# A change to a kernel

A Trainium2 kernel in Tile. Each change is traced through the code before it is run; then its result is given, and at the end why.

## The inputs

From the reference program:

~~~python
D_MODEL = 1024
BATCH = 1
SEQ = 256
DEPTH = 2
GRID_W = 64
CTX_LEN = 256
N_SUB = 3
N_MOD = 3 * N_SUB
D_FF = 2816
FFN_RES = 0.5
NORM_EPS = 1e-6
CHUNK = 128
D_A = 768
A_GROUPS = 6
A_GROUP_DIM = D_A // A_GROUPS
D_B = D_MODEL - D_A
S5_GROUP = 16
S5_GROUPS = D_B // S5_GROUP
S5_STATE = 64
N_DIR = 2
N_HEADS = 8
N_KV_HEADS = 2
HEAD_DIM = D_MODEL // N_HEADS
Q_PER_KV = N_HEADS // N_KV_HEADS
Q_DIM = N_HEADS * HEAD_DIM
KV_DIM = N_KV_HEADS * HEAD_DIM
ROPE_AXIS_DIM = HEAD_DIM // 2
ROPE_HALF = ROPE_AXIS_DIM // 2
ROPE_THETA = 10000.0
Q_BLOCK = 128
N_EVEN = (DEPTH + 1) // 2
N_ODD = DEPTH // 2
kernel_name = "hybrid_sgu_s5_gqa_prefix_dit_block"
~~~

The reference program's inputs, by name, type and shape:

~~~text
x: float32 [1, 256, 1024]
c: float32 [1, 1024]
ctx: float32 [1, 256, 1024]
c_ctx: float32 [1024]
w_mod: float32 [2, 1024, 9216]
b_mod: float32 [2, 9216]
norm_pre: float32 [2, 3, 1024]
norm_post: float32 [2, 3, 1024]
ffn_w_in: float32 [2, 2, 1024, 5632]
ffn_w_out: float32 [2, 2, 2816, 1024]
ab_w_in: float32 [1, 1024, 1792]
ab_w_out: float32 [1, 1024, 1024]
sgu_norm_g: float32 [1, 768]
sgu_w: float32 [1, 6, 128, 128]
sgu_b: float32 [1, 6, 128]
s5_lam_re: float32 [1, 2, 16, 64]
s5_lam_im: float32 [1, 2, 16, 64]
s5_log_step: float32 [1, 2, 16]
s5_b_re: float32 [1, 2, 16, 64, 16]
s5_b_im: float32 [1, 2, 16, 64, 16]
s5_c_re: float32 [1, 2, 16, 16, 64]
s5_c_im: float32 [1, 2, 16, 16, 64]
s5_d: float32 [1, 256]
s5_glu_w: float32 [1, 256, 256]
s5_glu_b: float32 [1, 256]
attn_w_qkv: float32 [1, 1024, 1536]
attn_w_out: float32 [1, 1024, 1024]
attn_q_norm: float32 [1, 128]
attn_k_norm: float32 [1, 128]
~~~

## The kernel

This version passes the check below. Parts that the changes do not touch are left out, as marked.

~~~python
import math
from contextlib import ExitStack
import numpy as np
import concourse.bacc as bacc
import concourse.bass as bass
import concourse.tile as tile
from concourse import mybir
from concourse.bass_utils import run_bass_kernel_spmd
F32 = mybir.dt.float32
F32R = mybir.dt.float32r
I32 = mybir.dt.int32
BF = mybir.dt.bfloat16
AF = mybir.ActivationFunctionType
ALU = mybir.AluOpType
PSUM = bass.MemoryType.PSUM
MAGIC = 12582912.0
LOG2E = 1.4426950408889634
LN2_HI = 0.693359375
LN2_LO = 0.6931471805599453 - 0.693359375
TWO_PI = 2.0 * math.pi
C1 = 6.28125
C2 = float(np.float32(np.floor((TWO_PI - C1) * 2.0 ** 19) / 2.0 ** 19))
C3 = TWO_PI - C1 - C2
def rev(t):
    st = t.ap[-1][0]
    return bass.AP(tensor=t.tensor, offset=t.offset + 63 * st,
                   ap=[list(x) for x in t.ap[:-1]] + [[64 * st, 2], [-st, 64]])
def two(t):
    return t.rearrange("p (a b) -> p a b", a=2)
class S5Prep:
    def __init__(self, K, pool, dram, small, d_bc):
        self.K, self.pool, self.sm = K, pool, small
        nc = K.nc
        self.dE = dram.tile([8, 128, 512], F32, name="dE")
        self.dP = dram.tile([8, 128, 1280], F32, name="dP")
        self.bc = pool.tile([128, 8, 2, 4, 16], F32, name="s5bc")
        self.d_bc = d_bc
        self.w = pool.tile([128, 54, 16], F32, name="s5w")
        self.nw = 0
        self.n2 = pool.tile([128, 16], I32, name="s5n2")
    def new(self):
        self.nw += 1
        assert self.nw <= 54
        return self.w[:, self.nw - 1, :]
    def exp(self, dst, x):
        nc = self.K.nc
        V = self.K.nc.vector
# ... lines 48 to 62 left out
    def sincos(self, s, c, a):
        V = self.K.nc.vector
# ... lines 65 to 86 left out
    def cmul(self, ore, oim, are, aim, bre, bim):
        V = self.K.nc.vector
        m = self.nw
        t, u = self.new(), self.new()
        V.tensor_tensor(t, are, bre, op=ALU.mult)
        V.tensor_tensor(u, aim, bim, op=ALU.mult)
        V.tensor_tensor(t, t, u, op=ALU.subtract)
        V.tensor_tensor(u, are, bim, op=ALU.mult)
        V.tensor_tensor(oim, aim, bre, op=ALU.mult)
        V.tensor_tensor(oim, oim, u, op=ALU.add)
        V.tensor_copy(ore, t)
        self.nw = m
    def unit(self, re, im):
        V = self.K.nc.vector
        m = self.nw
        t, u = self.new(), self.new()
        V.tensor_tensor(t, re, re, op=ALU.mult)
        V.tensor_tensor(u, im, im, op=ALU.mult)
        V.tensor_tensor(t, t, u, op=ALU.add)
        V.tensor_scalar(t, t, -0.5, 1.5, op0=ALU.mult, op1=ALU.add)
        V.tensor_tensor(re, re, t, op=ALU.mult)
        self.last = V.tensor_tensor(im, im, t, op=ALU.mult).ins
        self.nw = m
    def angles(self):
        V = self.K.nc.vector
# ... lines 112 to 123 left out
    def phasors(self):
        self.steps = [self.ph]
        for k in range(1, 7):
            br, bi = self.new(), self.new()
            self.cmul(br, bi, *self.steps[k - 1], *self.steps[k - 1])
            self.unit(br, bi)
            self.steps.append((br, bi))
    def small(self, r4):
        V = self.K.nc.vector
# ... lines 133 to 140 left out
        LP = pool.tile([128, 2, 8, 2, 5], F32, name="s5lp")
        P = [(self.new(), self.new()) for _ in range(5)]
# ... lines 143 to 148 left out
        def put(dst, src, i):
            for d in range(2):
                V.tensor_copy(dst[:, :, d, i[d]], src[:, d * 8:d * 8 + 8])
# ... lines 152 to 168 left out
        WP = pool.tile([128, 2, 8, 2, 4], F32, name="s5wp")
# ... lines 170 to 175 left out
    def table(self, d, q0, pool):
        G = self.K.nc.gpsimd
        E = self.E = pool.tile([128, 4, 2, 128], F32, name="s5E", tag="s5big", bufs=1)
        G.memset(E[:, :, 0, 0:1], 1.0)
        G.memset(E[:, :, 1, 0:1], 0.0)
        tmp = pool.tile([128, 2, 4, 64], F32, name="s5Et", tag="s5mid", bufs=1)
# ... lines 182 to 193 left out
    def table_out(self, d, q0):
        self.K.nc.sync.dma_start(self.dE[q0:q0 + 4, :, d * 256:(d + 1) * 256].rearrange("q p x -> p q x"),
                                 self.E.rearrange("p q r s -> p q (r s)"))
    def load(self):
        self.K.nc.sync.dma_start(self.bc.rearrange("p a b c d -> p (a b c d)"), self.d_bc)
    def zero(self, pool):
        self.bd = pool.tile([128, 2, 2, 4, 2, 16], F32, name="s5bd", tag="s5mid", bufs=1)
        self.cz = pool.tile([128, 2, 512], F32, name="s5cz", tag="s5big", bufs=1)
        self.K.nc.gpsimd.memset(self.bd.rearrange("p a b c d e -> p (a b c d e)"), 0.0)
        self.K.nc.gpsimd.memset(self.cz.rearrange("p a b -> p (a b)"), 0.0)
    def pair(self, q, pool):
        K = self.K
        nc = K.nc
        V = nc.vector
        bd, cz = self.bd, self.cz
        B = [self.bc[:, q, :, k, :] for k in range(4)]
        tb = pool.tile([128, 4, 2, 4, 16], F32, name="s5tb")
        tc_ = pool.tile([128, 4, 2, 5, 16], F32, name="s5tc")
        def prod(out, coef, mat, n):
            V.tensor_tensor(out, coef.unsqueeze(3).to_broadcast([128, 2, n, 16]),
                            mat.unsqueeze(2).to_broadcast([128, 2, n, 16]), op=ALU.mult)
# ... lines 215 to 233 left out
    def pair_pe(self, q, pool):
        K = self.K
        nc = K.nc
        V = nc.vector
        bd, cz = self.bd, self.cz
        st = pool.tile([128, 640], F32, name="s5st")
        ps = K.ps("wbt")
# ... lines 241 to 254 left out
        T = st[:, 512:640]
# ... lines 256 to 258 left out
    def pair_out(self, q):
        nc = self.K.nc
        nc.sync.dma_start(self.dP[q, :, 0:640], self.st)
        nc.sync.dma_start(self.dP[q, :, 640:1280].rearrange("p (r x) -> p r x", r=2), self.cz[:, :, 96:416])
class S5Main:
    def __init__(self, K, pool, dE, dP, r4):
        self.K, self.pool, self.dE, self.dP, self.r4 = K, pool, dE, dP, r4
        nc = K.nc
        self.u4 = pool.tile([128, 8, 128], F32, name="u4")
        self.yT = pool.tile([128, 2, 512], F32, name="s5y")
        self.H = []
        for i in range(2):
            h = pool.tile([128, 2, 2, 128], F32, name=f"s5H{i}")
            nc.gpsimd.memset(h[:, :, :, 0:1], 0.0)
            self.H.append(h)
        self.par = {}
    def load(self, q):
        nc = self.K.nc
        w = self.pool.tile([128, 512], F32, name="s5w", bufs=2)
        e = self.pool.tile([128, 2, 2, 128], F32, name="s5e", bufs=2)
        p = self.pool.tile([128, 768], F32, name="s5p", bufs=3)
        nc.sync.dma_start(w, self.dP[q, :, 0:512])
        nc.sync.dma_start(e.rearrange("p a b c -> p (a b c)"), self.dE[q])
        nc.sync.dma_start(p, self.dP[q, :, 512:1280])
        self.par[q] = (w, e, p)
    def fill(self, mt, ps, s=None):
        nc = self.K.nc
        c0, nch = (0, 128) if s is None else (64 * s, 64)
        for qq in range(4):
            for j in range(4):
                src = ps[32 * qq:32 * qq + 32].rearrange("p (c j) -> p j c", j=4)[:, j]
                dst = self.u4[32 * j:32 * j + 32, 4 * mt + qq, c0:c0 + nch]
                nc.scalar.activation(dst, src, AF.Copy)
    def states(self, q):
        K = self.K
        nc = K.nc
        V, G = nc.vector, nc.gpsimd
        w, E, _ = self.par[q]
        u = self.u4[:, q]
        ps = K.ps("s5x")
        for d in range(2):
            rhs = u if d == 0 else rev(u)
            for ri in range(2):
                i = d * 2 + ri
                o = ps[:, i * 128:(i + 1) * 128]
                nc.tensor.matmul(o if d == 0 else two(o), w[:, i * 128:(i + 1) * 128], rhs,
                                 start=True, stop=True)
        X = ps.rearrange("p (d r s) -> p d r s", d=2, r=2)
        Xr = self.pool.tile([128, 2, 2, 128], F32, name="s5X", bufs=1)
        Gs = self.pool.tile([128, 2, 2, 128], F32, name="s5G", bufs=1)
        H = self.H[q % 2]
        for d in range(2):
            P = self.pool.tile([128, 2, 2, 128], F32, name="s5P", bufs=1)
            for k in range(2):
                V.tensor_tensor(P[:, k], X[:, d], E[:, d, k].unsqueeze(1).to_broadcast([128, 2, 128]),
                                op=ALU.mult)
            V.tensor_tensor(Xr[:, d, 0], P[:, 0, 0], P[:, 1, 1], op=ALU.subtract)
            V.tensor_tensor(Xr[:, d, 1], P[:, 0, 1], P[:, 1, 0], op=ALU.add)
            r = self.r4[:, d * 8 + q:d * 8 + q + 1].to_broadcast([128, 128])
            for ri in range(2):
                V.tensor_tensor_scan(Gs[:, d, ri], r, Xr[:, d, ri], 0.0, op0=ALU.mult, op1=ALU.add)
            Q = self.pool.tile([128, 2, 2, 128], F32, name="s5Q", bufs=1)
# ... lines 321 to 323 left out
            G.tensor_tensor(H[:, d, 0, 1:128], Q[:, 0, 0, 0:127], Q[:, 1, 1, 0:127], op=ALU.add)
            G.tensor_tensor(H[:, d, 1, 1:128], Q[:, 0, 1, 0:127], Q[:, 1, 0, 0:127], op=ALU.subtract)
    def read_out(self, q):
        K = self.K
        nc = K.nc
        p = self.par.pop(q)[2]
        u = self.u4[:, q]
        H = self.H[q % 2]
        o = K.ps("s5yp")[:, 0:128]
        nc.tensor.matmul(o, p[:, 0:128], u, start=True, stop=False)
        for ri in range(2):
            c = 128 + 320 * ri
            nc.tensor.matmul(o, p[:, c + 32:c + 160], H[:, 0, ri], start=False, stop=False)
        for ri in range(2):
            c = 128 + 320 * ri
            nc.tensor.matmul(two(o), p[:, c + 160:c + 288], rev(H[:, 1, ri]), start=False, stop=(ri == 1))
        yq = self.yT[32 * (q % 4):32 * (q % 4) + 32, q // 4].rearrange("p (c j) -> p j c", j=4)
        for j in range(4):
            nc.scalar.activation(yq[:, j], o[32 * j:32 * j + 32], AF.Gelu_apprx_tanh)
def host_s5(inp):
    def g(n):
        return np.asarray(inp[n])[0]
# ... lines 346 to 350 left out
    small[:, 48:56] = np.tile(g("s5_d").reshape(8, 32), (1, 4)).T
# ... lines 352 to 357 left out
D, NT, FF = 1024, 4, 2816
NF = FF // 128
DEPTH = 2
GRID_W, ROPE_THETA = 64, 10000.0
EPS = 1e-6
CTX, LAT = 0, 1
N_FIN, N_FOUT = NF, NF // 2
CH_FFN = N_FIN + N_FOUT
CH_ABIN = 4 * CH_FFN
CH_ABOUT = CH_ABIN + 7
CH_QKV = CH_ABOUT + 4
CH_AOUT = CH_QKV + 6
N_CH = CH_AOUT + 4
C_AT = 3
NPE = 3
W_AT = (1, 3, 5)
POOL_SC = (4, 5, 6, 7)
CONV = {0: [(0, 0)], 1: [(0, 1)], 2: [(1, 0)], 3: [(1, 1)], 4: [(2, 0)], 5: [(2, 1)]}
class Kern:
    def __init__(self, tc, stack, I, out):
        self.tc, self.nc, self.I, self.out, self.stack = tc, tc.nc, I, out, stack
        self.mod_jobs = []
        self.chunks, self.order, self.next_load = {}, [], 0
        self.bank, self.held = 0, set()
    def setup(self):
        nc, tc, es, I = self.nc, self.tc, self.stack, self.I
        enter = es.enter_context
        self.per = enter(tc.tile_pool(name="per", bufs=1))
        self.wp = enter(tc.tile_pool(name="wp", bufs=2))
        self.tmp = enter(tc.tile_pool(name="tmp", bufs=2))
        self.psum = enter(tc.tile_pool(name="psum", bufs=1, space=PSUM))
        self.dram = enter(tc.tile_pool(name="dram", bufs=1, space=bass.MemoryType.DRAM))
        per = self.per
        self.x = per.tile([128, NT, D], F32, name="x")
        self.ccol = per.tile([128, 8, 2], F32, name="ccol")
        self.hhi = per.tile([128, 8, 512], F32R, name="hhi")
        self.hlo = per.tile([128, 8, 512], F32R, name="hlo")
        self.cond = per.tile([128, 2, D], F32, name="cond")
        self.cols = per.tile([128, 240], F32, name="cols")
        self.ident = per.tile([128, 128], F32, name="ident")
        self.mod = per.tile([128, DEPTH, 2, 72], F32, name="mod")
        self.A = per.tile([128, 2, 8], F32, name="A")
        self.mh = per.tile([128, 8], F32, name="mh")
        self.r4 = per.tile([128, 16], F32, name="r4")
        self.s5s = per.tile([128, 56], F32, name="s5s")
        self.junk_a = per.tile([128, 512], BF, name="junka")
        self.junk_v = per.tile([128, D], BF, name="junkv")
        nc.gpsimd.memset(self.mh, -0.5)
        self.bmod = self.cols[:, 0:144].rearrange("p (l i) -> p l i", l=DEPTH)
        self.gpre = self.cols[:, 144:192].rearrange("p (l j d) -> p l j d", l=DEPTH, j=3)
        self.gpost = self.cols[:, 192:240].rearrange("p (l j d) -> p l j d", l=DEPTH, j=3)
    def ps(self, name, hold=None):
        while self.bank in self.held:
            self.bank = (self.bank + 1) % 8
        b, self.bank = self.bank, (self.bank + 1) % 8
        if hold is not None:
            hold.add(b)
            self.held.add(b)
        return self.psum.tile([128, 512], F32, name=name, tag=f"ps{b}")
    def let(self, hold):
        self.held -= hold
    def need(self, ids):
        self.order += ids
    def load_upto(self, n, into=None, pieces=1):
        nc = self.nc
        while self.next_load < min(n, len(self.order)):
            c = self.order[self.next_load]
            raw = self.wp.tile([128, 2048], F32, name="wraw", tag="wraw", bufs=2)
            self.mark_dma = nc.sync.dma_start(raw, self.I["wts"][c]).ins
            if into:
                hi, lo = into
                raw = raw.rearrange("p (k n) -> p k n", k=8)
            else:
                hi = self.wp.tile([128, 2048], F32R, name="whi", tag="whi", bufs=3)
                lo = self.wp.tile([128, 2048], F32R, name="wlo", tag="wlo", bufs=3)
            for i in range(pieces):
                r, h, l = (z[:, i * z.shape[1] // pieces:(i + 1) * z.shape[1] // pieces] for z in (raw, hi, lo))
                nc.scalar.activation(h, r, AF.Copy)
                nc.vector.tensor_tensor(l, r, h.bitcast(F32), op=ALU.subtract)
            self.chunks[self.next_load] = (hi, lo)
            self.next_load += 1
    def chunk(self, ahead=2):
        i = self.used
        self.used += 1
        self.load_upto(i + 1 + ahead)
        return self.chunks.pop(i)
    used = 0
    def warm(self, f):
        self.nc.scalar.activation(self.junk_a[:, 0:1], self.mh[:, 0:1], f)
    def mod_queue(self, layer, idxs, streams):
        for idx in idxs:
            for dt in range(8):
                self.mod_jobs.append((layer, idx, dt, streams))
    def mods(self, n):
        with self.tc.issue_after(self.mark):
            self.mods_now(n)
    def mods_now(self, n):
        nc = self.nc
        self.mod_due += n
        while self.mod_due >= 1:
            self.mod_due -= 1
            if not self.mod_jobs:
                return
            layer, idx, dt, streams = self.mod_jobs.pop(0)
            t = self.wp.tile([128, D], F32, name="mraw", tag="mraw", bufs=2)
            nc.sync.dma_start(t, self.I["wmod"][layer, idx * 8 + dt])
            for s in streams:
                nc.vector.scalar_tensor_tensor(self.junk_v, t, 1.0, self.cond[:, s], op0=ALU.mult, op1=ALU.mult,
                                               accum_out=self.mod[:, layer, s, idx * 8 + dt:idx * 8 + dt + 1])
                if dt == 7:
                    m = self.mod[:, layer, s, idx * 8:idx * 8 + 8]
                    nc.vector.tensor_tensor(m, m, self.bmod[:, layer, idx * 8:idx * 8 + 8], op=ALU.add)
    def mods_need(self, layer, idx):
        while self.mod_jobs and self.mod_jobs[0][:2] <= (layer, idx):
            self.mod_due = 0
            self.mods_now(1)
    def scale_cols(self, layer, j, streams):
        nc = self.nc
        self.mods_need(layer, 3 * j + 1)
        for s in streams:
            nc.vector.scalar_tensor_tensor(self.A[:, s], self.mod[:, layer, s, (3 * j + 1) * 8:(3 * j + 2) * 8], 1.0,
                                           self.gpre[:, layer, j], op0=ALU.add, op1=ALU.mult)
    def gate_rows(self, layer, j, weight, streams):
# ... lines 481 to 483 left out
        for s in streams:
            col = self.tmp.tile([128, 8], F32, name="ggc")
            nc.vector.scalar_tensor_tensor(col, self.mod[:, layer, s, (3 * j + 2) * 8:(3 * j + 3) * 8], weight,
                                           self.gpost[:, layer, j], op0=ALU.mult, op1=ALU.mult)
            g = self.tmp.tile([128, D], F32, name="gg", tag="gg", bufs=2)
# ... lines 489 to 496 left out
    def rstd2(self, ss):
        self.nc.vector.scalar_tensor_tensor(ss[:, 2:3], ss[:, 0:1], EPS, ss[:, 1:2], op0=ALU.add, op1=ALU.add)
        self.nc.gpsimd.tensor_tensor(ss[:, 2:3], ss[:, 2:3], self.mh[:, 0:1], op=ALU.pow)
    def rstd(self, ms, n=1):
        nc = self.nc
        nc.gpsimd.tensor_scalar(ms, ms, EPS, None, op0=ALU.add)
        nc.gpsimd.tensor_tensor(ms, ms, self.mh[:, :n], op=ALU.pow)
    def post(self, t, y, gg, store=False):
        nc = self.nc
        ss = self.tmp.tile([128, 4], F32, name="ssy", bufs=4)
        for h in range(2):
            nc.scalar.activation(self.junk_a, y[h], AF.Square, scale=1.0 / 32.0, accum_out=ss[:, h:h + 1])
            nc.vector.tensor_tensor(y[h], y[h], gg[:, h * 512:(h + 1) * 512], op=ALU.mult)
        self.rstd2(ss)
        for h in range(2):
            sl = slice(h * 512, (h + 1) * 512)
            nc.vector.scalar_tensor_tensor(self.x[:, t, sl], y[h], ss[:, 2:3], self.x[:, t, sl],
                                           op0=ALU.mult, op1=ALU.add)
            if store:
                nc.sync.dma_start(self.out[(t - 2) * 128:(t - 1) * 128, sl], self.x[:, t, sl])
    def pre(self, t, tag="xn"):
        nc = self.nc
        ss = self.tmp.tile([128, 4], F32, name="ssx", bufs=4)
        for h in range(2):
            sq = nc.scalar.activation(self.junk_a, self.x[:, t, h * 512:(h + 1) * 512], AF.Square, scale=1.0 / 32.0,
                                      accum_out=ss[:, h:h + 1])
        self.rstd2(ss)
        xn = self.tmp.tile([128, D], F32, name="xn", tag=tag, bufs=2)
        for h in range(2):
            sl = slice(h * 512, (h + 1) * 512)
            last = nc.vector.tensor_scalar(xn[:, sl], self.x[:, t, sl], ss[:, 2:3], None, op0=ALU.mult)
        self.xn[t], self.mark_sq, self.mark_xn = xn, sq.ins, last.ins
    def pre_t(self, toks, layer, j):
        nc = self.nc
        s, nt = toks[0] // 2, len(toks)
        n = 128 * nt
        xn = [self.xn.pop(t) for t in toks]
        per = 512 // n
        for k0 in range(0, 8, per):
# ... lines 536 to 543 left out
    def h_parts(self, p, s, k, tok, layer, j, on_vector):
        nc = self.nc
        h32 = self.tmp.tile([128, 256], F32, name="h32", bufs=3)[:, :tok.stop - tok.start]
        self.mark_h = nc.scalar.activation(h32, p, AF.Identity, scale=self.A[:, s, k:k + 1],
                                           bias=self.mod[:, layer, s, 24 * j + k:24 * j + k + 1]).ins
        sl = (slice(None), k, tok)
        nc.vector.tensor_copy(self.hhi[sl], h32)
        eng = nc.vector if on_vector else nc.gpsimd
        eng.tensor_tensor(self.hlo[sl], h32, self.hhi[sl].bitcast(F32), op=ALU.subtract)
    def mm_w_stat(self, out, hi, lo, col, sl):
        nc = self.nc
        for k in range(8):
            w1, w2 = hi[:, k, col:col + 128], lo[:, k, col:col + 128]
            nc.tensor.matmul(out, w1, self.hhi[:, k, sl], start=(k == 0), stop=False)
            nc.tensor.matmul(out, w1, self.hlo[:, k, sl], start=False, stop=False)
            nc.tensor.matmul(out, w2, self.hhi[:, k, sl], start=False, stop=(k == 7))
    def mm_a_stat(self, outs, ahi, alo, whi, wlo, first, last):
        nc = self.nc
        for i, o in enumerate(outs):
            nc.tensor.matmul(o, ahi, whi[i], start=first, stop=False)
            nc.tensor.matmul(o, ahi, wlo[i], start=False, stop=False)
        for i, o in enumerate(outs):
            nc.tensor.matmul(o, alo, whi[i], start=False, stop=last)
# ... lines 567 to 570 left out
        def do(c, w, a, t, hs=(0, 1)):
            for f in range(2):
                sl = slice(t * 128 - t0, t * 128 - t0 + 128)
                halves = [[p[:, f, h * 512:(h + 1) * 512] for h in hs] for p in w]
                self.mm_a_stat([y[t][h] for h in hs], a[0][:, f, sl], a[1][:, f, sl], *halves,
                               first=(c == 0 and f == 0), last=(c == n_chunks - 1 and f == 1))
        n0 = n_chunks - tail
        held = {}
# ... lines 579 to 616 left out
        def finish(t, y):
            s = t // 2
            self.post(t, y, gg[s], nxt is None)
            if nxt and s in nxt[2]:
                self.pre(t)
                if t == 0 and nxt[:2] == (0, 1):
                    with self.tc.issue_after(self.mark_sq):
                        self.warm(AF.Gelu_apprx_tanh)
                if not both:
                    self.h_wait.append(([t], *nxt[:2]))
                elif t % 2:
                    self.h_wait.append(([t - 1, t], *nxt[:2]))
        return finish
    def h_ready(self):
        if self.h_wait:
            self.pre_t(*self.h_wait.pop(0))
    def ffn(self, layer, which, order, nxt, extra=False):
        nc, tc = self.nc, self.tc
# ... lines 635 to 638 left out
        with tc.tile_pool(name="act", bufs=1, reuse_waits="tile") as ap:
            act = ap.tile([128, NF, ntok], F32, name="act")
            def swiglu(f, g, u, sl):
                a = act[:, f, sl.start - c0:sl.stop - c0]
                nc.scalar.activation(a, g, AF.Silu)
                self.mark = nc.vector.tensor_tensor(a, u, a, op=ALU.mult).ins
            def split(f, w, sl):
                n = sl.stop - sl.start
                p = self.ps("gu")
                self.mm_w_stat(p[:, 0:n], *w, 0, sl)
                self.mm_w_stat(p[:, n:2 * n], *w, 128, sl)
                swiglu(f, p[:, 0:n], p[:, n:2 * n], sl)
            def wv(ahead=2):
                return [p.rearrange("p (k n) -> p k n", k=8) for p in self.chunk(ahead)]
            def first():
                w = [wv(0), wv(0)]
                for s in range(2):
                    if s:
                        self.h_ready()
                    for f in range(3):
                        if f == len(w):
                            w.append(wv(0))
                        split(f, w[f], slice(256 * s, 256 * s + 256))
                self.mods(3 * self.mod_rate)
            def by_token(f, w, t, a):
                p = self.ps("gu")[:, 0:256]
                tok = slice(t * 128, t * 128 + 128)
                for k in range(8):
                    self.mm_a_stat([p], self.hhi[:, k, tok], self.hlo[:, k, tok], [w[0][:, k]], [w[1][:, k]],
                                   first=(k == 0), last=(k == 7))
                nc.scalar.activation(a[:, f], p[:, 0:128], AF.Silu)
                self.mark = nc.vector.tensor_tensor(a[:, f], p[:, 128:256], a[:, f], op=ALU.mult).ins
            def by_token_t(t, a):
                p = self.ps("at")[:, 0:384]
                for f in range(3):
                    nc.tensor.transpose(p[:, f * 128:(f + 1) * 128], a[:, f], self.ident)
                tok = slice(t * 128 - c0, t * 128 - c0 + 128)
                nc.scalar.activation(act[:, 0:3, tok], p.rearrange("p (f t) -> p f t", f=3), AF.Copy)
            def first_single():
                w = [wv(0), wv(0)]
                t0 = 2 * order[0]
                a = [ap.tile([128, 3, 128], F32, name="tact", bufs=2) for _ in range(2)]
# ... lines 681 to 691 left out
            def rest(f):
                w = wv()
                sl = slice(c0, c0 + ntok)
                if both:
                    g, u = self.ps("g"), self.ps("u")
                    self.mm_w_stat(g, *w, 0, sl)
                    self.mm_w_stat(u, *w, 128, sl)
                    swiglu(f, g, u, sl)
                else:
                    split(f, w, sl)
                if not extra or f < NF - 2:
                    self.mods(self.mod_rate)
            f = 3
            if extra:
                with tc.tile_pool(name="s5v", bufs=1) as vp, ExitStack() as es:
                    prep = S5Prep(self, vp, self.dram, self.s5s, self.I["s5b"])
                    self.start(act, wv, swiglu, prep)
                    ep = es.enter_context(tc.tile_pool(name="extra", bufs=1, reuse_waits="tile"))
# ... lines 710 to 723 left out
            with tc.tile_pool(name="fb", bufs=3, reuse_waits="tile") as fb:
                ready = {}
                def parts(c):
                    return ready.pop(c) if c in ready else new_parts(c)
                def new_parts(c):
                    hi = fb.tile([128, 2, ntok], F32R, name="ahi")
                    lo = fb.tile([128, 2, ntok], F32R, name="alo")
                    src = act[:, 2 * c:2 * c + 2]
                    nc.scalar.activation(hi, src, AF.Copy)
                    nc.vector.tensor_tensor(lo, src, hi.bitcast(F32), op=ALU.subtract)
                    return hi, lo
# ... lines 735 to 745 left out
        def at(f, job, *a):
            jobs.setdefault(f, []).append((job, a))
# ... lines 748 to 757 left out
    def mixer0(self, nxt):
        nc, tc, I = self.nc, self.tc, self.I
        V = nc.vector
        with tc.tile_pool(name="m0", bufs=1, reuse_waits="tile") as mp:
            S = S5Main(self, mp, self.s5.dE, self.s5.dP, self.r4)
            uT = mp.tile([128, 6, 512], F32, name="uT")
            wsT = mp.tile([128, 6, 128], F32, name="wsT")
            bsB = mp.tile([128, 6, 128], F32, name="bsB")
            sc = mp.tile([128, 8], F32, name="sgc")
            glw = mp.tile([128, 2, 256], F32, name="glw")
# ... lines 768 to 771 left out
            def wv(ahead=2):
                return [p.rearrange("p (k n) -> p k n", k=8) for p in self.chunk(ahead)]
            def s5_in(w, s):
                p = self.ps("us5")
                for mt in range(2):
                    self.mm_w_stat(p[:, mt * 256:(mt + 1) * 256], *w, 128 * mt, slice(256 * s, 256 * s + 256))
                return p
            def fill(p, s):
                for mt in range(2):
                    S.fill(mt, p[:, mt * 256:(mt + 1) * 256], s)
            vals = {}
            def value(b, w, t):
                if b not in vals:
                    vals[b] = (mp.tile([128, NT, 256], F32, name="vh", bufs=2),
                               mp.tile([128, NT, 2, 2], F32, name="mv", bufs=2),
                               mp.tile([128, 8], F32, name="rsv", bufs=2))
# ... lines 788 to 796 left out
                for g in range(2):
                    st = mp.tile([128, 6], F32, name="bst", bufs=4)
                    V.bn_stats(st, vh[:, t, g * 128:(g + 1) * 128])
                    V.bn_aggr(mv[:, t, g], st)
            def norm(b, t):
                vh, mv, rs = vals[b]
                r = rs[:, 2 * t - 2:2 * t + 2]
                V.tensor_copy(r.rearrange("p (t g) -> p t g", g=2), mv[:, t - 1:t + 1, :, 1])
                self.rstd(r, 4)
                for i in (t - 1, t):
                    for g in range(2):
                        v = vh[:, i, g * 128:(g + 1) * 128]
                        V.tensor_scalar(v, v, mv[:, i, g, 0:1], rs[:, 2 * i + g:2 * i + g + 1],
                                        op0=ALU.subtract, op1=ALU.mult)
            def mix(b):
                vh = vals.pop(b)[0]
                for g in range(2):
                    gg = 2 * b + g
                    p = self.ps("mix")
                    for t in range(NT):
                        nc.tensor.matmul(p[:, t * 128:(t + 1) * 128], vh[:, t, g * 128:(g + 1) * 128],
                                         wsT[:, gg], start=True, stop=True)
                    V.scalar_tensor_tensor(uT[:, gg].rearrange("p (n t) -> p n t", n=NT),
                                           p.rearrange("p (n t) -> p n t", n=NT), sc[:, gg:gg + 1],
                                           bsB[:, gg].unsqueeze(1).to_broadcast([128, NT, 128]),
                                           op0=ALU.mult, op1=ALU.add)
            def gate(g, w, a):
                p = self.ps("ug")
                self.mm_w_stat(p, *w, 128 * a, slice(0, 512))
                t = mp.tile([128, 512], F32, name="ug", bufs=2)
                nc.scalar.activation(t, p, AF.Gelu_apprx_tanh)
                self.mark = V.tensor_tensor(uT[:, g], uT[:, g], t, op=ALU.mult).ins
                if g >= 4:
                    self.mods(2)
            def slot(k):
                if 2 <= k < 10:
                    S.read_out(k - 2)
                if k < 8:
                    S.states(k)
                    if k < 7:
                        S.load(k + 1)
# ... lines 838 to 874 left out
            def put(k, src):
                nc.scalar.activation(self.hhi[:, k], src, AF.Copy)
                V.tensor_tensor(self.hlo[:, k], src, self.hhi[:, k].bitcast(F32), op=ALU.subtract)
            for g in range(3):
                put(g, uT[:, g])
            for m in range(2):
# ... lines 881 to 883 left out
                yb = mp.tile([128, 512], F32, name="ug", bufs=2)
# ... lines 885 to 891 left out
    def mixer1(self, nxt):
        nc, tc, I = self.nc, self.tc, self.I
        V = nc.vector
        scale = 128 ** -0.5
        with tc.tile_pool(name="m1", bufs=1, reuse_waits="tile") as mp:
            gB = mp.tile([128, 2, 128], F32, name="gB")
            nc.sync.dma_start(gB.rearrange("p a b -> p (a b)"), I["qkg"].to_broadcast([128, 256]))
            tab = mp.tile([128, 2, 2, 2, 128], F32, name="tab")
            for i in (1, 0):
                nc.sync.dma_start(tab[:, i].rearrange("p a b c -> p (a b c)"), I["rope"])
            def tables(i):
                for t in range(2):
                    nc.gpsimd.tensor_tensor(tab[:, i, t, 0], tab[:, i, t, 0], gB[:, i], op=ALU.mult)
                    r, g = [z.rearrange("p (a h c) -> p a h c", a=2, h=2) for z in (tab[:, i, t, 1], gB[:, i])]
                    for h in range(2):
                        nc.gpsimd.tensor_tensor(r[:, :, h], r[:, :, h], g[:, :, 1 - h], op=ALU.mult)
            kT = [mp.tile([128, 2, 512], F32R, name=f"kT{i}") for i in range(2)]
            qT = [mp.tile([128, 8, 256], F32R, name=f"qT{i}") for i in range(2)]
            vv = [mp.tile([128, NT, 256], F32R, name=f"v{i}") for i in range(2)]
            def squares(ss, p, n):
                for h in range(n):
                    nc.scalar.activation(self.junk_a[:, :128], p[:, h * 128:(h + 1) * 128], AF.Square,
                                         scale=128 ** -0.5, accum_out=ss[:, h:h + 1])
            def normed(name, p, n):
                o = mp.tile([128, 4, 128], F32, name=name, tag="w2", bufs=7)[:, :n]
                ss = mp.tile([128, 4], F32, name="ssh", bufs=3)
                squares(ss, p, n)
                self.rstd(ss[:, :n], n)
                V.tensor_tensor(o, p.rearrange("p (h d) -> p h d", h=n),
                                ss[:, :n].unsqueeze(2).to_broadcast([128, n, 128]), op=ALU.mult)
                return o
            def roped(out, src, i, t, n):
                b = mp.tile([128, 4, 128], F32, name="rb", tag="w2", bufs=7)[:, :n]
                x5 = src.rearrange("p n (a h c) -> p n a h c", a=2, h=2)
                b5 = b.rearrange("p n (a h c) -> p n a h c", a=2, h=2)
                s4 = tab[:, i, t, 1].rearrange("p (a h c) -> p a h c", a=2, h=2)
                for h in range(2):
                    V.tensor_tensor(b5[:, :, :, h], x5[:, :, :, 1 - h],
                                    s4[:, :, h].unsqueeze(1).to_broadcast([128, n, 2, 32]), op=ALU.mult)
                V.tensor_tensor(out, src, tab[:, i, t, 0].unsqueeze(1).to_broadcast([128, n, 128]), op=ALU.mult)
                self.mark = V.tensor_tensor(out, out, b, op=ALU.add).ins
            hq = {2: set(), 3: set()}
            qp = {t: [self.ps("q", hq[t]), self.ps("q", hq[t])] for t in (2, 3)}
            def q_part(c, w, t):
                for f in range(2):
                    k = 2 * c + f
                    sl = slice(t * 128, t * 128 + 128)
                    self.mm_a_stat(qp[t], self.hhi[:, k, sl], self.hlo[:, k, sl],
                                   *[[p[:, f, h * 512:(h + 1) * 512] for h in range(2)] for p in w],
                                   first=(k == 0), last=(k == 7))
            def q_chunk(ahead):
                return [p.rearrange("p (f d) -> p f d", f=2) for p in self.chunk(ahead)]
            rq = mp.tile([128, 2, 8], F32, name="rq")
            qn = {}
            def q_post(t, h2):
                q = qn[t, h2] = mp.tile([128, 4, 128], F32, name="qn", tag="w2", bufs=7)
                roped(q, qp[t][h2].rearrange("p (h d) -> p h d", h=4), 0, t - 2, 4)
                squares(rq[:, t - 2, 4 * h2:4 * h2 + 4], qp[t][h2], 4)
            def q_scale(t):
                self.let(hq[t])
                self.rstd(rq[:, t - 2], 8)
                nc.gpsimd.tensor_scalar(rq[:, t - 2], rq[:, t - 2], scale, None, op0=ALU.mult)
            def q_t(t, h2):
                r = qn.pop((t, h2))
                pt = self.ps("qt")
                for h in range(4):
                    nc.tensor.transpose(pt[:, h * 128:(h + 1) * 128], r[:, h], self.ident)
                pt = pt.rearrange("p (h t) -> p h t", h=4)
                sl = (slice(None), slice(4 * h2, 4 * h2 + 4), slice((t - 2) * 128, (t - 1) * 128))
                nc.scalar.activation(qT[0][sl], pt, AF.Copy)
                V.tensor_tensor(qT[1][sl], pt, qT[0][sl].bitcast(F32), op=ALU.subtract)
            kn = {}
            def kv_mm(t):
                p = self.ps("kv")
                tok = slice(t * 128, t * 128 + 128)
                for k in range(8):
                    self.mm_a_stat([p], self.hhi[:, k, tok], self.hlo[:, k, tok], [wkv[k // 4][0][:, k % 4]],
                                   [wkv[k // 4][1][:, k % 4]], first=(k == 0), last=(k == 7))
                n = kn[t] = normed("kn", p[:, 0:256], 2)
                if t >= 2:
                    roped(n, n, 1, t - 2, 2)
                else:
                    V.tensor_tensor(n, n, gB[:, 1].unsqueeze(1).to_broadcast([128, 2, 128]), op=ALU.mult)
                nc.scalar.activation(vv[0][:, t], p[:, 256:512], AF.Copy)
                V.tensor_tensor(vv[1][:, t], p[:, 256:512], vv[0][:, t].bitcast(F32), op=ALU.subtract)
            def k_t(t):
                n = kn.pop(t)
                tok = slice(t * 128, t * 128 + 128)
                pt = self.ps("kt")
                for h in range(2):
                    nc.tensor.transpose(pt[:, h * 128:(h + 1) * 128], n[:, h], self.ident)
                pt = pt[:, 0:256].rearrange("p (h t) -> p h t", h=2)
                nc.scalar.activation(kT[0][:, :, tok], pt, AF.Copy)
                V.tensor_tensor(kT[1][:, :, tok], pt, kT[0][:, :, tok].bitcast(F32), op=ALU.subtract)
            tables(1)
            self.warm(AF.Exp)
            w = q_chunk(2)
            q_part(0, w, 2)
            q_part(0, w, 3)
            wkv = [[p.rearrange("p (k n) -> p k n", k=4) for p in self.chunk(a)] for a in (1, 1)]
            kv_mm(2)
            kv_mm(3)
            self.h_ready()
            kv_mm(0)
            k_t(2)
            k_t(3)
            kv_mm(1)
            tables(0)
            w = q_chunk(1)
            q_part(1, w, 2)
            k_t(0)
            q_part(1, w, 3)
            k_t(1)
            w = [q_chunk(1), q_chunk(0)]
            self.load_upto(self.used + 1, [z[:, :, 0:256] for z in (self.hhi, self.hlo)])
            w3 = self.chunk(0)
            q_part(2, w[0], 2)
# ... lines 1009 to 1011 left out
            q_scale(2)
            with tc.issue_after(self.mark):
                w0 = self.chunk(0)
            q_part(2, w[0], 3)
# ... lines 1016 to 1018 left out
            def scores(u):
                t = u // 4
                for i in range(2):
                    h = 2 * (u % 4) + i
                    kv = h // 4
                    p = self.ps("s")
                    q1, q2 = (z[:, h, t * 128:(t + 1) * 128] for z in qT)
                    nc.tensor.matmul(p, q1, kT[0][:, kv], start=True, stop=False)
                    nc.tensor.matmul(p, q1, kT[1][:, kv], start=False, stop=False)
                    nc.tensor.matmul(p, q2, kT[0][:, kv], start=False, stop=True)
                    mx = mp.tile([128, 4], F32, name="mx", bufs=4)
                    V.tensor_reduce(mx[:, 0:1], p, axis=mybir.AxisListType.X, op=ALU.max)
                    V.tensor_scalar(mx[:, 1:2], mx[:, 0:1], rq[:, t, h:h + 1], -1.0, op0=ALU.mult, op1=ALU.mult)
                    pr = mp.tile([128, 4, 128], F32, name="pr", tag="w2", bufs=7).rearrange("p a b -> p (a b)")
# ... lines 1033 to 1035 left out
                    dg = mp.tile([128, 128], F32, name="dg", bufs=4)
                    nc.gpsimd.tensor_scalar(dg, self.ident, mx[:, 3:4], None, op0=ALU.mult)
                    probs[u, i] = pr, dg
            def probs_t(u):
                PT = [mp.tile([128, NT, 256], F32R, name=f"PT{i}", bufs=2) for i in range(2)]
                for i in range(2):
                    pr, dg = probs.pop((u, i))
                    pt = self.ps("pt")
                    for c in range(4):
                        nc.tensor.matmul(pt[:, c * 128:(c + 1) * 128], pr[:, c * 128:(c + 1) * 128], dg,
                                         start=True, stop=True)
                    pt = pt.rearrange("p (c t) -> p c t", c=4)
                    sl = slice(i * 128, (i + 1) * 128)
                    last = (nc.scalar.activation(PT[0][:, :, sl], pt, AF.Copy).ins,
                            V.tensor_tensor(PT[1][:, :, sl], pt, PT[0][:, :, sl].bitcast(F32), op=ALU.subtract).ins)
                PTs[u] = PT
                return last
            def attend(u):
                t, h, kv = u // 4, 2 * (u % 4), u % 4 // 2
                PT = PTs.pop(u)
                o = self.ps("o")[:, 0:256]
                for c in range(4):
                    v1, v2 = (z[:, c, kv * 128:(kv + 1) * 128] for z in vv)
                    nc.tensor.matmul(o, v1, PT[0][:, c], start=(c == 0), stop=False)
                    nc.tensor.matmul(o, v1, PT[1][:, c], start=False, stop=False)
                    nc.tensor.matmul(o, v2, PT[0][:, c], start=False, stop=(c == 3))
                o = o.rearrange("p (h t) -> p h t", h=2)
                sl = (slice(None), slice(h, h + 2), slice(256 + t * 128, 384 + t * 128))
                nc.scalar.activation(self.hhi[sl], o, AF.Copy)
                V.tensor_tensor(self.hlo[sl], o, self.hhi[sl].bitcast(F32), op=ALU.subtract)
            y, hy = {}, set()
            def project(t, h, cs, wo):
                if (t, h) not in y:
                    y[t, h] = self.ps("y", hy)
                tok = slice(t * 128, t * 128 + 128)
                for c in cs:
                    for f in range(2):
                        k = 2 * c + f
                        hi, lo = (z[:, 4 * f + 2 * h:4 * f + 2 * h + 2] if c == 3 else
                                  z[:, f * 1024 + h * 512:f * 1024 + (h + 1) * 512] for z in wo[c])
                        o = y[t, h].rearrange("p (a b) -> p a b", a=2) if c == 3 else y[t, h]
                        self.mm_a_stat([o], self.hhi[:, k, tok], self.hlo[:, k, tok], [hi], [lo],
                                       first=(k == 0), last=(k == 7))
            wo = {3: w3, 0: w0}
            for i in range(10):
# ... lines 1081 to 1091 left out
                    finish = self.boundary(1, 1, 1.0, (LAT,), nxt)
                if i == 7 or i == 8:
                    project(2, i - 7, range(4), wo)
                    if i == 8:
                        finish(2, [y[2, 0], y[2, 1]])
                if i >= 3:
                    attend(i - 3)
                if 4 <= i <= 5:
                    with tc.issue_after(last[0]), tc.issue_after(last[1]):
                        self.load_upto(self.used + 1)
                    wo[i - 3] = self.chunk(0)
            attend(7)
            project(3, 0, (0, 1), wo)
            project(3, 1, (0,), wo)
            self.load_upto(self.used + 1)
            project(3, 1, (1,), wo)
            self.load_upto(self.used + 2)
            self.h_ready()
            project(3, 0, (2, 3), wo)
            project(3, 1, (2,), wo)
            self.load_upto(self.used + 3)
            project(3, 1, (3,), wo)
            with tc.issue_after(self.mark_act):
                self.warm(AF.Silu)
            finish(3, [y[3, 0], y[3, 1]])
            self.let(hy)
    def build(self):
        nc, I = self.nc, self.I
# ... lines 1120 to 1128 left out
        self.xn, self.h_wait = {}, []
        with self.tc.manual_schedule(engines={mybir.EngineType.PE, mybir.EngineType.Pool}):
            self.mod_rate = 1.2
            self.ffn(0, 0, both, (0, 1, both), extra=True)
            self.mod_rate = 1.75
            self.mixer0((0, 2, both))
# ... lines 1135 to 1138 left out
    def start(self, act, wv, swiglu, prep):
        E = mybir.EngineType
        with self.tc.tile_pool(name="start", bufs=1) as sp:
            with self.tc.manual_schedule(engines={E.DVE, E.Activation, E.SP}):
                self.start_ordered(sp, act, swiglu)
        nc = self.nc
# ... lines 1145 to 1152 left out
        self.mod_queue(1, range(5, 9), (LAT,))
        with self.tc.issue_after(prep.last):
            self.mods(3 * self.mod_rate)
    def start_ordered(self, sp, act, swiglu):
        nc, I = self.nc, self.I
        V = nc.vector
# ... lines 1159 to 1169 left out
        raw, wraw, queue = {}, [], []
        ring = [act[:, 4 + 2 * i:6 + 2 * i].rearrange("p a n -> p (a n)") for i in range(5)]
        ring += [self.wp.tile([128, D], F32, name="mraw", tag="mraw", bufs=2) for _ in range(2)]
        ring += [sp.tile([128, D], F32, name=f"mraw{i}") for i in range(2)]
# ... lines 1174 to 1177 left out
        def fetch(n):
            for _ in range(n):
                if not queue:
                    return
                kind, i = queue.pop(0)
                if kind == "w":
                    t = self.wp.tile([128, 2048], F32, name="wraw", tag="wraw", bufs=2)
                    nc.sync.dma_start(t, I["wts"][i])
                    wraw.append(t)
                else:
                    raw[i] = ring[len(raw) % len(ring)]
                    nc.sync.dma_start(raw[i], I["wsc"][i - 8] if 8 <= i < 8 + NPE else I["wmod"][0, i])
        fetch(9)
        xT = act[:, 14:22]
        hold, tp, pg = set(), {}, []
        def transposes(t, ks):
            for k in ks:
                nc.tensor.transpose(tp[k][:, t * 128:(t + 1) * 128], xn[t][:, k * 128:(k + 1) * 128], self.ident)
# ... lines 1196 to 1199 left out
        for t in range(NT):
            self.pre(t, ("xn", "gg")[t // 2])
            xn[t] = self.xn.pop(t)
            if t == C_AT:
                for i in (LAT, CTX):
# ... lines 1205 to 1207 left out
        def prod(i):
            sums[i] = sp.tile([128, D], F32, name="prod", bufs=2)
            nc.gpsimd.tensor_tensor(sums[i], raw[i], self.cond[:, LAT], op=ALU.mult)
        def accum(i):
            p = sums.pop(i)
            nc.scalar.activation(p, p, AF.Copy, accum_out=self.mod[:, 0, LAT, i:i + 1])
        def dot(i, s):
            V.scalar_tensor_tensor(self.junk_v, raw[i], 1.0, self.cond[:, s], op0=ALU.mult, op1=ALU.mult,
                                   accum_out=self.mod[:, 0, s, i:i + 1])
        def gemv(k):
            for r in range(8):
                nc.tensor.matmul(pg[k % 2][:, 2 * k:2 * k + 2], raw[8 + k][:, r * 128:(r + 1) * 128], self.ccol[:, r],
                                 start=(r == 0), stop=(r == 7))
        def evacuate(k):
            if k % 2:
                V.tensor_copy(xT[:, k], tp[k])
            else:
                nc.scalar.activation(xT[:, k], tp[k], AF.Copy)
# ... lines 1226 to 1238 left out
        def columns(k):
            for src, i in ((self.mod[:, 0, :, k], k), (pg[k % 2][:, 2 * k:2 * k + 2] if k < NPE else self.mod[:, 0, :, 8 + k], 8 + k)):
                V.tensor_tensor(self.mod[:, 0, :, i], src, self.bmod[:, 0, i:i + 1].to_broadcast([128, 2]), op=ALU.add)
            V.scalar_tensor_tensor(self.A[:, :, k], self.mod[:, 0, :, 8 + k], 1.0,
                                   self.gpre[:, 0, 0, k:k + 1].to_broadcast([128, 2]), op0=ALU.add, op1=ALU.mult)
        w = []
        def convert_hi(f, piece):
            if piece == 0:
                w.append([self.wp.tile([128, 2048], F32R, name=n, tag=n, bufs=3) for n in ("whi", "wlo")])
            sl = slice(piece * 1024, piece * 1024 + 1024)
            nc.scalar.activation(w[f][0][:, sl], wraw[f][:, sl], AF.Copy)
        def convert_lo(f, piece):
            sl = slice(piece * 1024, piece * 1024 + 1024)
            V.tensor_tensor(w[f][1][:, sl], wraw[f][:, sl], w[f][0][:, sl].bitcast(F32), op=ALU.subtract)
        def mm(f, k):
            for i, o in enumerate(acc[f]):
                w1, w2 = (z[:, k * 256 + i * 128:k * 256 + (i + 1) * 128] for z in w[f])
                nc.tensor.matmul(o, w1, self.hhi[:, k], start=(k == 0), stop=False)
                nc.tensor.matmul(o, w1, self.hlo[:, k], start=False, stop=False)
                nc.tensor.matmul(o, w2, self.hhi[:, k], start=False, stop=(k == 7))
# ... lines 1259 to 1262 left out
        for k in range(8):
            columns(k)
            for s in both:
                h32 = h32s[s] = self.tmp.tile([128, 256], F32, name="h32", bufs=3)
# ... lines 1267 to 1306 left out
def host(inp):
    f = {k: np.asarray(v) for k, v in inp.items()}
    A = np.ascontiguousarray
    wts = np.empty((N_CH, 128, 2048), np.float32)
    def put(c, w, kt, col):
        wts[c] = w[kt.start * 128:kt.stop * 128][:, col].reshape(len(kt), 128, -1).transpose(1, 0, 2).reshape(128, 2048)
# ... lines 1313 to 1351 left out
def kernel(**inputs):
    arrays = host(inputs)
    nc = bacc.Bacc("TRN2", target_bir_lowering=False, num_devices=1, dynamic_dma_scratch_size=1024)
    I = {k: nc.dram_tensor(k, v.shape, mybir.dt.from_np(v.dtype), kind="ExternalInput").ap()
         for k, v in arrays.items()}
    out = nc.dram_tensor("out", (256, D), F32, kind="ExternalOutput").ap()
    with tile.TileContext(nc) as tc, ExitStack() as stack:
        Kern(tc, stack, I, out).build()
    r = run_bass_kernel_spmd(nc, [arrays], core_ids=[0])
    return r.results[0]["out"].reshape(1, 256, D)
~~~

## The check

Each version is built for the chip and then run in the instruction-level simulator with its race detector on. The run must end, and the outputs must be finite and agree with the reference within bounds. A version can fail by a data race, a semaphore race, a deadlock, NaN or inf, wrong values, a read of memory that it has not written, or a refusal by the build. The simulator fills memory that was never written with NaN and refuses most reads of bytes that still belong to an earlier tile. Tile gives a tile its slot at its first write; tiles of one tag take their slots in the order in which the code first writes them, while other ready work may be reordered; a deadlock over slots is found when the kernel is built. The race detector takes semaphore waits and drains, with what follows from them, as order. Queue order serves between TensorE's matmuls and transposes, except in the row-tile case below; on another engine it does not order a compute instruction's write after an earlier compute instruction's read, whatever the distance. It also counts as data races, when nothing orders them, two engines on one PSUM bank and 32-partition quadrant, reads included; two matmuls from different row tiles of one tiling mode into one bank and quadrant; and two Pool instructions in which different Q7 cores both read or both write the same 16 partitions, the cores being counted from each operand's start partition. A wait on an engine's compute instruction covers its earlier compute instructions. Most reads of SBUF or PSUM bytes last written under another tensor's name are refused, padding included.

## Change 1, to the kernel above

~~~diff
--- before.py
+++ after.py
@@ -371,7 +371,7 @@
 C_AT = 3
 NPE = 3
 W_AT = (1, 3, 5)
-POOL_SC = (4, 5, 6, 7)
+POOL_SC = (3, 4, 5, 6)
 CONV = {0: [(0, 0)], 1: [(0, 1)], 2: [(1, 0)], 3: [(1, 1)], 4: [(2, 0)], 5: [(2, 1)]}
 class Kern:
     def __init__(self, tc, stack, I, out):
@@ -960,13 +960,16 @@
                 sl = (slice(None), slice(4 * h2, 4 * h2 + 4), slice((t - 2) * 128, (t - 1) * 128))
                 nc.scalar.activation(qT[0][sl], pt, AF.Copy)
                 V.tensor_tensor(qT[1][sl], pt, qT[0][sl].bitcast(F32), op=ALU.subtract)
-            kn = {}
+            kn, kp = {}, {}
             def kv_mm(t):
                 p = self.ps("kv")
                 tok = slice(t * 128, t * 128 + 128)
                 for k in range(8):
                     self.mm_a_stat([p], self.hhi[:, k, tok], self.hlo[:, k, tok], [wkv[k // 4][0][:, k % 4]],
                                    [wkv[k // 4][1][:, k % 4]], first=(k == 0), last=(k == 7))
+                kp[t] = p
+            def kv_post(t):
+                p = kp.pop(t)
                 n = kn[t] = normed("kn", p[:, 0:256], 2)
                 if t >= 2:
                     roped(n, n, 1, t - 2, 2)
@@ -991,11 +994,16 @@
             wkv = [[p.rearrange("p (k n) -> p k n", k=4) for p in self.chunk(a)] for a in (1, 1)]
             kv_mm(2)
             kv_mm(3)
+            kv_post(2)
             self.h_ready()
+            with tc.issue_after(self.mark_h):
+                kv_post(3)
             kv_mm(0)
+            kv_post(0)
             k_t(2)
             k_t(3)
             kv_mm(1)
+            kv_post(1)
             tables(0)
             w = q_chunk(1)
             q_part(1, w, 2)
~~~

### Trace

1. Hunks, in order.
 - `POOL_SC = (4, 5, 6, 7)` becomes `(3, 4, 5, 6)`: it selects jobs in `start_ordered`, touching `raw`, the `prod` tiles (bufs=2) and columns of `self.mod`.
 - `kv_mm` is split. The matmuls stay and store `kp[t] = p`. `kv_post(t)` takes `kp.pop(t)` and does norm, rope and the `vv` copies. It touches the `kv` PSUM bank, tag `w2` (7 slots), `ssh` (3), `kn` and `vv`.
 - The call order becomes mm2, mm3, post2, `h_ready`, post3 under `issue_after(self.mark_h)`, mm0, post0, k_t(2), k_t(3), mm1, post1.

2. `POOL_SC`. The visible helpers are `prod(i)`, which reads `raw[i]` on Pool, and `accum(i)`, which pops `sums[i]`. Is job 3 fetched before its product, and not also done by `dot`? The lines that use the tuple are left out, so nothing is concluded from this hunk. The width stays four and index 3 lies in the same 0..7 range.

3. Names and `w2` order. `kp[t]` is set for 2, 3, 0 and 1 before each `kv_post(t)`, and each is popped once. First-write order in `w2` is kn2, rb, kn3, rb, kn0, kn1, as before. k_t(2) and k_t(3) follow post2 and post3, so `kn.pop(t)` finds its entry. This part closes.

4. PSUM banks. `ps` skips `self.held`, and every bank tag `ps{b}` has one slot, since the pool has `bufs=1`. Before the kv calls, `qp = {t: [self.ps("q", hq[t]), self.ps("q", hq[t])] for t in (2, 3)}` holds four banks, and `self.let(hq[t])` comes only in `q_scale`, later. So at most four banks rotate; call them X0..X3 starting with the kv calls.
 - kv_mm(2): X0.
 - kv_mm(3): X1.
 - kv_post(2) takes no bank. It reads X0.

5. How many banks does `h_ready` take? It calls `pre_t(toks, ...)`, with `n = 128 * nt`, `per = 512 // n` and `for k0 in range(0, 8, per)`. Only this one `h_ready` stands between the kv work of tokens 2, 3 and that of 0, 1, and both kv_mm(0) and kv_mm(1) read `hhi` for their tokens after it. So the pop is the pair [0, 1], which `boundary` appends as `([t - 1, t], ...)`. Then nt = 2, n = 256, per = 2, giving groups k0 = 0, 2, 4, 6. The body is partly left out, but a group is 2 × 256 fp32 = 512 columns, a full 2 KiB bank, which the Trainium skill gives as the per-partition bank size. Transposes write PSUM, and `h_parts` receives that PSUM piece as `p`.
 - k0 = 0: X2. k0 = 2: X3. k0 = 4: X0. k0 = 6: X1.

6. X0, third group: it must follow all readers of kv2's tile. Those are in kv_post(2), written before `h_ready`, and nothing in them needs the third group. The wait ends normally.

7. X1, fourth group: it must follow all readers of kv3's tile. Those are the `squares` activations, the normalising `V.tensor_tensor`, and the `vv[0]`/`vv[1]` reads in kv_post(3). They are written after `h_ready`, inside `with tc.issue_after(self.mark_h):`. Could ACT run them early? `self.mark_h` is reassigned on every `h_parts` call, so at that point it is the last activation of the pair, for k = 7, which reads the fourth group. It is an ACT instruction, so each ACT instruction traced in kv_post(3) is ordered behind it.
 The cycle: transposes of k = 6, 7 into X1 wait for release of kv3's tile; the release waits for `squares(ss, p, n)` and the `vv[0][:, 3]` copy; these wait for `mark_h`; `mark_h` reads the result of those transposes. Nothing breaks it.

8. Could the rotation avoid X1? Any further held bank would shrink the ring and bring reuse sooner. Relabelling the starting bank changes nothing: with four free banks, the fifth and sixth allocations are the first and second again. Before the change kv3's readers preceded `h_ready`, so the same reuse had no such loop. PE being in manual order also prevents the transposes from being delayed past later work usefully; the loop does not depend on that.

9. Remaining places. kv_mm(0) and kv_mm(1) would take X2 and X3, whose readers are `h_parts`; post0 and post1 directly follow their matmuls. No further fault is needed there.

10. Weighing. The slot loop over X1 is certain on every schedule and is found while the kernel is built, before any value exists. The `POOL_SC` use stays unseen. The remaining doubt is the left-out body of `pre_t`, whose bank count is inferred from `per`. The forecast is a deadlock over the PSUM slot.

Verdict before the run: it deadlocks (chance of passing: 7 in 100).

### Result

The version deadlocked.

~~~text
DeadlockException: Deadlock detected!
Tile whi_10356 (needed by I-10358, InstActivation from kernel.py::435) is waiting for a slot of tag 'whi' (without tag= or offset=, a tile's tag is its name) of pool 'wp' (bufs=3); all of that tag's slots are held by whi_10012, whi_10104, whi_10134.
Tile wraw_10400 (needed by I-10401, InstDMACopy from kernel.py::426) is waiting for a slot of tag 'wraw' (without tag= or offset=, a tile's tag is its name) of pool 'wp' (bufs=2); all of that tag's slots are held by wraw_10354, wraw_10394.
Tile tp_10241 (needed by I-10242, InstMatmult from kernel.py::539) is waiting for a slot of tag 'ps5' of pool 'psum' (bufs=1); all of that tag's slots are held by kv_10163.
If the tiles on a line above must be live at the same time, raise bufs= for their tag or give some of them another tag.
  line 1366, in kernel: with tile.TileContext(nc) as tc, ExitStack() as stack:
~~~

## Trying a fix

Step 7 found this. On the third tile line of the message, `tp_10241` (line 539) is the fourth group's tile, `ps5` is X1, and `kv_10163` is token 3's tile. The repair must empty X1 before `h_ready` while `kv_post(3)` stays behind `mark_h`.

~~~diff
--- before.py
+++ after.py
@@ -996,4 +996,7 @@
             kv_mm(3)
             kv_post(2)
+            kc = mp.tile([128, 4, 128], F32, name="kc", tag="w2", bufs=7).rearrange("p a b -> p (a b)")
+            V.tensor_copy(kc, kp[3])
+            kp[3] = kc
             self.h_ready()
             with tc.issue_after(self.mark_h):
~~~

The copy becomes the last reader of X1 and waits for token 3's matmuls but not for `mark_h`, so the fourth group gets its bank. The norm, Pool work and `vv` copies then read SBUF and may follow `mark_h`. `w2` meets kn2, rb, kc, kn3, rb, kn0, kn1: seven tiles in seven slots, with kn2 released by `k_t(2)` before the queries. The fp32 copy keeps the values. The unseen use of `POOL_SC` remains the main risk. Chance of passing: 84 in 100.

The patched version passed the check.

The run confirms that emptying X1 before `h_ready` ends the deadlock; the patched version was not run on a chip. The patch cures the fault and keeps the change, but spends a DVE copy ahead of the `h` work and a turn of `w2`. That `tp_10241` is the fourth group's tile and `kv_10163` token 3's was stated as fact, yet rests on left-out lines of `pre_t`. `POOL_SC` was not tested alone. "The repair must empty X1 before `h_ready`" is too strict: holding X1 in `self.held` until the readers in `kv_post(3)` are written would also keep the fourth group off it.

## Why change 1 failed

A single-slot bank cannot pass to a new tile while a reader of the old tile is ordered after work that needs the new one. The rule comes from the one slot per tag `ps{b}`, the rotation in `ps`, and the message. Before the change, `kv_mm(3)` held its matmuls and their readers together, ahead of `h_ready`, so freeing the bank waited on nothing in the pair's groups.

On a chip. The build stops while the instructions are being ordered, so no program exists and nothing reaches a chip.

The trace in hindsight. Step 7 decided it, on the bank count of steps 4 and 5.

Step 9 is false in "kv_mm(0) and kv_mm(1) would take X2 and X3". After the four groups `kv_mm(0)` takes X2, but `k_t(2)` and `k_t(3)` take X3 and X0 first, so `kv_mm(1)` takes X1. Step 8 is too broad in "Any further held bank would shrink the ring and bring reuse sooner": with X1 itself held, the groups would take X2, X3, X0, X2, and X0 would still be reused at the third group.

Step 5 rested on the partly left-out `pre_t` and `boundary` for one bank per group and the pair [0, 1]; the message and the passing run fit both without printing either. Step 2 left `POOL_SC` open; the patched version keeps that tuple, so the check accepts it there.

To carry over. When readers of a rotating single-slot PSUM bank are moved behind an instruction with `issue_after`, count the banks allocated up to that instruction, held ones excluded, and see whether any needs the bank those readers still keep.
